# A change to a kernel

A Trainium2 kernel in Tile for eight cores. Each change is traced through the code before it is run; then its result is given, and at the end why.

## The inputs

From the reference program:

~~~python
D_MODEL = 1024
BATCH = 1
SEQ = 1024
DEPTH = 1
DEC_BATCH = 1
DEC_SEQ = 512
PAST_LEN = 128
HEAD_DIM = 64
DIFF_HEADS = 4
DIFF_QK_DIM = HEAD_DIM
DIFF_V_DIM = 2 * HEAD_DIM
GQA_HEADS = 8
GQA_KV_HEADS = 2
GQA_GROUP = GQA_HEADS // GQA_KV_HEADS
DIFF_WIDTH = DIFF_HEADS * DIFF_V_DIM
GQA_WIDTH = GQA_HEADS * HEAD_DIM
MIX_WIDTH = DIFF_WIDTH + GQA_WIDTH
COL_SIZES = (DIFF_HEADS * 2 * DIFF_QK_DIM,
             DIFF_HEADS * 2 * DIFF_QK_DIM,
             DIFF_HEADS * DIFF_V_DIM,
             GQA_HEADS * HEAD_DIM,
             GQA_KV_HEADS * HEAD_DIM,
             GQA_KV_HEADS * HEAD_DIM)
IN_COLS = sum(COL_SIZES)
SPLITS = [int(v) for v in np.cumsum(COL_SIZES)[:-1]]
ROPE_THETA = 500000.0
PARTIAL_ROPE_DIM = HEAD_DIM // 4
AXIAL_THETA = 10000.0
GRID_W = 64
Q_BLOCK = 128
N_MEM = 256
XATTN_HEADS = 4
XATTN_HEAD_DIM = D_MODEL // XATTN_HEADS
D_FF = 2816
CONV_WIDTH = 3
EPS = 1e-6
kernel_name = "hybrid_diff_gqa2d_memxattn_convffn_encoder"
~~~

The reference program's inputs, by name, type and shape, before any split over the cores:

~~~text
x_prompt: bfloat16 [1, 1024, 1024]
x_sample: bfloat16 [1, 512, 1024]
mem_prompt: bfloat16 [1, 256, 1024]
mem_sample: bfloat16 [1, 256, 1024]
norm_mix_g: bfloat16 [1, 1024]
w_in: bfloat16 [1, 1024, 2304]
lambda_q1: bfloat16 [1, 64]
lambda_k1: bfloat16 [1, 64]
lambda_q2: bfloat16 [1, 64]
lambda_k2: bfloat16 [1, 64]
diff_subln_g: bfloat16 [1, 128]
gqa_q_norm_g: bfloat16 [1, 64]
gqa_k_norm_g: bfloat16 [1, 64]
w_out: bfloat16 [1, 1024, 1024]
norm_xattn_g: bfloat16 [1, 1024]
norm_mem_g: bfloat16 [1, 1024]
w_xq: bfloat16 [1, 1024, 1024]
w_xkv: bfloat16 [1, 1024, 2048]
w_xo: bfloat16 [1, 1024, 1024]
norm_ffn_g: bfloat16 [1, 1024]
w_up: bfloat16 [1, 1024, 5632]
conv_w: bfloat16 [1, 3, 5632]
conv_b: bfloat16 [1, 5632]
w_down: bfloat16 [1, 2816, 1024]
final_norm_g: bfloat16 [1024]
~~~

## The kernel

This version passes the check below. Parts that the changes do not touch are left out, as marked.

~~~python
import math
from contextlib import ExitStack
import numpy as np
import concourse.bass as bass
from concourse import mybir
F32 = mybir.dt.float32
F32R = mybir.dt.float32r
BF = mybir.dt.bfloat16
F16 = mybir.dt.float16
A = mybir.AluOpType
AF = mybir.ActivationFunctionType
AX = mybir.AxisListType
EPS = 1e-6
NV = 4 * 129 + 2 * 65
def input_shard_spec():
    c = ("core_a", "core_b", "hbm")
    return {"x_prompt": (None, c, None), "x_sample": (None, c, None)}
def _rope(pos, dim, theta):
    inv = theta ** (-np.arange(0, dim, 2, dtype=np.float32) / np.float32(dim))
    ang = pos.astype(np.float32)[:, None] * inv[None, :].astype(np.float32)
    return np.cos(ang), np.sin(ang)
def _tables():
    tab = np.zeros((8, 128, 2, 160), np.float32)
    for c in range(8):
        own = c * 128 + np.arange(128)
        smp = np.concatenate([own[64:], c * 64 + np.arange(64)])
        for t, pos in enumerate((own, smp)):
            cp, sp = _rope(pos, 16, 500000.0)
            cr, sr = _rope(pos // 64, 32, 10000.0)
            cc, sc = _rope(pos % 64, 32, 10000.0)
            tab[c, :, t] = np.concatenate(
                [cp, cp, -sp, sp, cr, cr, cc, cc, -sr, sr, -sc, sc], axis=1
            )
    return tab.reshape(8 * 128, 320)
def kernel(tc, ins, outs):
    nc = tc.nc
    es = ExitStack()
    pid = nc.partition_id()
    G8 = [list(range(8))]
    pat = "R p f -> S p R f"
    w_in = ins["w_in"][0].rearrange("(k p) c -> p k c", p=128)
    def bc(ap, shape):
        return ap.to_broadcast(shape)
    with es:
        nc.scalar.preload_act_table_set("natural_log_exp_and_others")
        P0 = es.enter_context(tc.sbuf_pool(name="p0", bufs=1, reuse_waits="tile"))
        GPC = tc.sbuf_pool(name="gath", bufs=1, side="right", reuse_waits="tile")
        GP = GPC.__enter__()
        PA = tc.sbuf_pool(name="pa", bufs=1, reuse_waits="tile")
        pa = PA.__enter__()
        PSTC = tc.psum_pool(name="pst", bufs=1, reuse_waits="tile")
        pst = PSTC.__enter__()
        def psum(shape, dt, tag):
            return pst.tile(shape, dt, name=tag, tag=tag, bufs={"S": 4, "s2": 2, "m": 1, "o": 1}[tag])
        xs_in, xp_in = ins["x_sample"][0], ins["x_prompt"][0]
        xt = pa.tile([128, 2, 1024], BF, name="xt", tag="t4")
        vmix = pa.tile([8, 128], BF, name="vmix")
        idf = P0.tile([128, 128], F32, name="idf")
        idn = nc.inline_tensor(np.eye(128, dtype=np.float32), name="idn")
        wg = pa.tile([128, 8, 256], BF, name="wg", tag="w4")
        gqk = pa.tile([128, 2, 64], BF, name="gqk")
        nc.sync.dma_start(out=xt[:, 0, :], in_=xp_in[:, :])
        nc.scalar.dma_start(
            out=vmix[:], in_=ins["norm_mix_g"][0].rearrange("(k p) -> k p", p=128)
        )
        nc.sync.dma_start(out=xt[64:128, 1, :], in_=xs_in[:, :])
        nc.scalar.dma_start(out=idf[:], in_=idn[:, :])
        nc.sync.dma_start(out=wg[:], in_=w_in[:, :, 2048:2304])
        nc.scalar.dma_start(out=gqk[:, 0, :], in_=ins["gqa_k_norm_g"][0].partition_broadcast(128))
        nc.scalar.dma_start(out=gqk[:, 1, :], in_=ins["gqa_q_norm_g"][0].partition_broadcast(128))
        def load_in(c0):
            wst = pa.tile([128, 8, 512], BF, name="wst", tag="wst", bufs=3)
            nc.sync.dma_start(out=wst[:], in_=w_in[:, :, c0 : c0 + 512])
            return wst
        wgq = load_in(1536)
        wdk = load_in(512)
        tabd = nc.inline_tensor(_tables(), name="ropetab")
        tab = pa.tile([128, 2, 160], F32, name="tab")
        nc.gpsimd.dma_start(
            out=tab[:].rearrange("p t c -> p (t c)"), in_=tabd[bass.ds(pid * 128, 128), :]
        )
        wv = load_in(1024)
        vec1 = pa.tile([128, 128], BF, name="vec1")
        vec2 = pa.tile([88, 128], BF, name="vec2")
        row = 0
        for nm in ("norm_mem_g", "norm_xattn_g", "norm_ffn_g", "norm_mem_g"):
            nc.sync.dma_start(
                out=vec1[row : row + 8, :], in_=ins[nm][0].rearrange("(k p) -> k p", p=128)
            )
            row += 8
        nc.sync.dma_start(
            out=vec1[32:76, :], in_=ins["conv_b"][0].rearrange("(k p) -> k p", p=128)
        )
        nc.sync.dma_start(
            out=vec1[76:120, :], in_=ins["conv_w"][0, 2].rearrange("(k p) -> k p", p=128)
        )
        nc.sync.dma_start(
            out=vec1[120:128, :], in_=ins["norm_mem_g"][0].rearrange("(k p) -> k p", p=128)
        )
        nc.sync.dma_start(
            out=vec2[:], in_=ins["conv_w"][0, 0:2].rearrange("j (k p) -> (j k) p", p=128)
        )
        ktg = GP.tile([128, 8, 2, 192], F32R, name="ktg")
        ktd = GP.tile([128, 8, 8, 192], F16, name="ktd")
        vag = GP.tile([128, 8, 2, 130], F16, name="vag")
        vad = GP.tile([128, 8, 2, 516], F16, name="vad")
        qtP = GP.tile([128, 8, 128], F32R, name="qtP")
        qtS = GP.tile([128, 8, 64], F32R, name="qtS")
        qtd = GP.tile([128, 8, 192], F16, name="qtd")
        oneb = P0.tile([128, 128], BF, name="oneb")
        nc.vector.memset(oneb[:], 1.0)
        oneh = P0.tile([128, 128], F16, name="oneh")
        nc.vector.memset(oneh[:], 1.0)
        negh = P0.tile([1, 128], F16, name="negh")
        nc.vector.memset(negh[:], -1.0)
        epsT = P0.tile([128, 1], F32, name="epsT")
        nc.vector.memset(epsT[:], EPS)
        vmg = pa.tile([128, 2, 130], F16, name="vmg")
        nc.vector.memset(vmg[:], 1.0)
        vmd = pa.tile([128, 2, 516], F16, name="vmd")
        nc.vector.memset(vmd[:], 1.0)
        augk = [pa.tile([128, 8, 128], F16, name=f"aug{t}", tag=f"aug{t}") for t in range(2)]
        for t in range(2):
            nc.vector.memset(augk[t][:, :, 64:65], -1.0)
        nc.gpsimd.memset(ktg[64:128].bitcast(F32), 0.0)
        nc.gpsimd.memset(ktg[64:65].bitcast(F32), -1.0)
        nc.vector.memset(qtP[64:128].bitcast(F32), 0.0)
        nc.vector.memset(qtS[64:128].bitcast(F32), 0.0)
        idr = P0.tile([128, 128], F32R, name="idr")
        idh = P0.tile([128, 128], F16, name="idh")
        idb = P0.tile([128, 128], BF, name="idb")
        nc.vector.tensor_copy(idb[:], idf[:])
        nc.vector.tensor_copy(idr[:], idf[:])
        nc.vector.tensor_copy(idh[:], idf[:])
        def rsqrt_into(out, ssq, n, parts=128):
            nc.scalar.activation(out, ssq, AF.Ln, bias=epsT[0:parts], scale=1.0 / n)
            return nc.scalar.activation(out, out, AF.Exp, scale=-0.5)
        junk = pa.tile([128, 512], F32, name="junk", tag="gs")[:].bitcast(BF)
        st = pa.tile([128, 8], F32, name="st")
        rx = pa.tile([128, 2], F32, name="rx")
        nc.vector.memset(st[:], 1024.0)
        nc.scalar.activation(junk, xt[:, 0, :], AF.Square, accum_out=st[:, 0:1])
        nc.scalar.activation(
            junk[64:128], xt[64:128, 1, :], AF.Square, accum_out=st[64:128, 1:2]
        )
        rsqrt_into(rx[:], st[:, 0:2], 1024)
        rx8 = pa.tile([128, 2], F32, name="rx8")
        nc.vector.tensor_scalar(out=rx8[:], in0=rx[:], scalar1=0.125, scalar2=None, op0=A.mult)
        vecT = P0.tile([128, 216], F32, name="vecT")
        pv = psum([128, 8], BF, "S")
        nc.tensor.transpose(pv[:], vmix[:], idb[0:8, 0:8])
        nc.vector.tensor_copy(vecT[:, 0:8], pv[:])
        def gcol(base, k):
            return vecT[:, base + k : base + k + 1]
        xT = P0.tile([128, 8, 192], BF, name="xT")
        xgR = pa.tile([128, 8, 192], F32R, name="xgR")
        xgH = pa.tile([128, 8, 192], F16, name="xgH")
        for hf in range(2):
            px = psum([128, 4, 192], BF, "S")
            for kk in range(4):
                k = hf * 4 + kk
                nc.tensor.transpose(px[:, kk, 0:128], xt[:, 0, k * 128 : k * 128 + 128], idb[:])
                nc.tensor.transpose(
                    px[:, kk, 128:192], xt[64:128, 1, k * 128 : k * 128 + 128], idb[64:128, 64:128]
                )
            ks = slice(hf * 4, hf * 4 + 4)
            nc.vector.tensor_tensor(
                out=xgR[:, ks, :], in0=px[:],
                in1=bc(vecT[:, hf * 4 : hf * 4 + 4].unsqueeze(2), [128, 4, 192]), op=A.mult,
            )
            nc.scalar.activation(xT[:, ks, :], px[:], AF.Copy)
            nc.gpsimd.tensor_copy(xgH[:, ks, :], xgR[:, ks, :].bitcast(F32))
        wg32 = pa.tile([128, 8, 128], F32R, name="wg32")
        nc.vector.tensor_copy(wg32[:, 0:4, :], wg[:, 0:4, 0:128])
        nc.scalar.activation(wg32[:, 4:8, :], wg[:, 4:8, 0:128], AF.Copy)
        tA = pa.tile([128, 2, 2, 64], F32, name="tA")
        tB = pa.tile([128, 2, 2, 64], F32, name="tB")
        gk32 = pa.tile([128, 2, 64], F32, name="gk32")
        nc.gpsimd.tensor_copy(gk32[:, 0, :], gqk[:, 0, :])
        nc.gpsimd.tensor_scalar(
            out=gk32[:, 1, :], in0=gqk[:, 1, :], scalar1=0.125, scalar2=None, op0=A.mult
        )
        for w in range(2):
            for t in range(2):
                nc.gpsimd.tensor_tensor(
                    out=tA[:, t, w, :], in0=tab[:, t, 32:96], in1=gk32[:, w, :], op=A.mult
                )
                gsw = gk32[:, w, :].rearrange("p (b s i) -> p b s i", b=2, s=2)
                tbv = tB[:, t, w, :].rearrange("p (b s i) -> p b s i", b=2, s=2)
                tsn = tab[:, t, 96:160].rearrange("p (b s i) -> p b s i", b=2, s=2)
                for s in range(2):
                    nc.gpsimd.tensor_tensor(
                        out=tbv[:, :, s, :], in0=tsn[:, :, s, :], in1=gsw[:, :, 1 - s, :], op=A.mult
                    )
        CE = "vpavpavp"
        def cast_w(src):
            out = []
            for hf in range(2):
                w32 = pa.tile([128, 4, 512], F32R, name="w32", tag="w32", bufs=2)
                for kk in range(4):
                    k = hf * 4 + kk
                    e = CE[k]
                    if e == "v":
                        nc.vector.tensor_copy(w32[:, kk, :], src[:, k, :])
                    elif e == "p":
# ... lines 206 to 209 left out
            return out
        def lhs(x, k, t):
            return x[:, k, 0:128] if t == 0 else x[:, k, 64:192]
        def proj(w, x, t, ps):
            for k in range(8):
                nc.tensor.matmul(ps, lhsT=lhs(x, k, t), rhs=w[k], start=k == 0, stop=k == 7)
        def gqa_norm_rope(ps, t, w, n, out):
            y = pa.tile([128, 512], F32, name="gy", tag="gy", bufs=3)[:, 0 : n * 64]
            sq = pa.tile([128, 512], F32, name="gs", tag="gs")[:, 0 : n * 64]
            ss = pa.tile([128, 8], F32, name="gss", tag="gss", bufs=2)[:, 0:n]
# ... lines 220 to 243 left out
        def diff_tok(w32, t, sc, with_lo, aug):
            pg = psum([128, 512], F32, "s2")
            proj(w32, xgR, t, pg[:])
            y = pa.tile([128, 512], F32, name="dy", tag="gy", bufs=3)
            nc.scalar.activation(y[:], pg[:], AF.Copy, scale=sc)
            y3 = y[:].rearrange("p (h d) -> p h d", d=64)
            ra = pa.tile([128, 8, 16], F32, name="ra", tag="ra", bufs=2)
            rb = pa.tile([128, 8, 16], F32, name="rb", tag="rb", bufs=2)
# ... lines 252 to 267 left out
            else:
                nc.gpsimd.tensor_copy(aug[:, :, 65:128], y3[:, :, 0:63])
        def diff_transpose(augs, dst):
            for hf in range(2):
                pt = psum([128, 4, 192], F16, "S")
# ... lines 273 to 278 left out
                if hf == 0:
                    nc.vector.tensor_copy(dst[:, 0:4, :], pt[:])
                else:
                    nc.scalar.activation(dst[:, 4:8, :], pt[:], AF.Copy)
        cc_cm = tc.collective(
            replica_groups=G8,
            shared_outs=[ktg[0:64], ktd[:], vag[:], vad[:]],
            sems=4,
        )
        cc = cc_cm.__enter__()
        def gather(i, dst, src):
            cc.remote_dma_broadcast_einops(
                dst.rearrange("p r a b -> p r (a b)"), src.rearrange("p a b -> p (a b)"),
                remote_sem=cc.sems[i], repeat=pat,
            )
        wq32 = cast_w(wgq)
        gkr = pa.tile([128, 2, 128], F32R, name="gkr")
# ... lines 296 to 308 left out
        gqr = pa.tile([128, 2, 512], F32R, name="gqr", tag="t4")
# ... lines 310 to 314 left out
        kgm = pa.tile([64, 2, 192], F32R, name="kgm")
# ... lines 316 to 326 left out
        wkv = pa.tile([128, 8, 2, 128], BF, name="wkv", tag="w4")
        wx = ins["w_xkv"][0].rearrange("(k p) c -> p k c", p=128)
        mtt = pa.tile([128, 4, 1024], BF, name="mtt", tag="wst", bufs=3)
# ... lines 330 to 334 left out
        for i in range(2):
            nc.sync.dma_start(out=wkv[:, :, i, :], in_=wx[:, :, bass.ds(pid * 128 + i * 1024, 128)])
        lamv = pa.tile([128, 4, 64], BF, name="lamv")
        for i, nm in enumerate(("lambda_q1", "lambda_k1", "lambda_q2", "lambda_k2")):
            nc.sync.dma_start(out=lamv[:, i, :], in_=ins[nm][0].partition_broadcast(128))
        subg = P0.tile([128, 128], BF, name="subg")
# ... lines 341 to 359 left out
        for t in range(2):
# ... lines 361 to 368 left out
            if t == 0:
                kdm = pa.tile([128, 8, 192], F16, name="kdm")
                diff_transpose(augk, kdm)
                gather(2, ktd[:], kdm[:])
        gather(3, vad[:], vmd[:])
        for i, dst in enumerate((ktg[0:64], vag[:], ktd[:], vad[:])):
            cc.wait_inc(cc.sems[i], 16, acquire=[dst])
        cc_cm.__exit__(None, None, None)
        ATC = tc.sbuf_pool(name="att", bufs=2, side="right", reuse_waits="tile")
        at = ATC.__enter__()
        oT = P0.tile([128, 8, 192], F16, name="oT")
        ktgs = at.tile([128, 2, 512], F32R, name="ktgs", bufs=1)
        ktds = at.tile([128, 8, 512], F16, name="ktds", bufs=1)
        odall = at.tile([128, 2, 2, 128], F32, name="odall", bufs=1)
# ... lines 383 to 390 left out
        sub8 = at.tile([128, 128], F32, name="sub8", bufs=1)
        nc.gpsimd.tensor_scalar(out=sub8[:], in0=subg[:], scalar1=0.8, scalar2=None, op0=A.mult)
        mxa = at.tile([128, 24], BF, name="mxa", bufs=1)
        def rowmax(cols, n):
            pm = pst.tile([1, 512], F32, name="pm", tag="m")
            for i in range(n):
                nc.tensor.matmul(
                    pm[:, i * 128 : i * 128 + 128],
                    lhsT=mxa[:, cols + i : cols + i + 1],
                    rhs=idb[:],
                    start=True,
                    stop=True,
                )
            return pm
        mxp = at.tile([128, 12, 2], F32, name="mxp", bufs=1)
        def stile(i, hf, lhsT, rhs):
            S = psum([128, 512], F32, "S")
            nc.tensor.matmul(S[:], lhsT=lhsT, rhs=rhs, start=True, stop=True)
            nc.vector.tensor_reduce(out=mxp[:, i, hf : hf + 1], in_=S[:], axis=AX.X, op=A.max)
        def spass_g(g):
# ... lines 411 to 424 left out
            for u in range(2):
                h = g * 4 + 2 * u
                S = psum([128, 512], F32, "S")
# ... lines 428 to 441 left out
        def pv_g(g):
            Pt = [at.tile([128, 4, 512], F16, name="P", tag="P", bufs=3) for _ in range(2)]
            P = [Pt[j // 4][:, j % 4, :] for j in range(8)]
# ... lines 445 to 454 left out
            Ps = at.tile([128, 4, 256], F16, name="Ps", tag="Ps")
# ... lines 456 to 469 left out
            O = pst.tile([128, 6, 65], F32, name="O", tag="o")
# ... lines 471 to 489 left out
            rec = at.tile([128, 6], F32, name="rec", tag="rec")
            nc.vector.reciprocal(rec[:], O[:, :, 64])
            on = at.tile([128, 6, 64], F16, name="on", tag="on")
# ... lines 493 to 495 left out
            for u in range(2):
                kt = 4 + 2 * g + u
                po = pst.tile([128, 256], F16, name="po", tag="m")
# ... lines 499 to 505 left out
        def spass_d(h):
# ... lines 507 to 518 left out
            S = psum([128, 512], F32, "S")
# ... lines 520 to 539 left out
        def pv_d(h):
            P = at.tile([128, 2, 8, 128], F16, name="P", tag="P", bufs=3)
# ... lines 542 to 557 left out
            Ps = at.tile([128, 4, 2, 64], F16, name="Ps", tag="Ps")
            s2 = pst.tile([128, 4, 2, 64], F32, name="s2", tag="s2", bufs=2)
# ... lines 560 to 569 left out
            O = pst.tile([128, 3, 129], F32, name="O", tag="o")
# ... lines 571 to 588 left out
            rec = at.tile([128, 3], F32, name="rec", tag="recd")
            recn = at.tile([128, 3], F32, name="recn", tag="recn")
# ... lines 591 to 594 left out
            t1 = at.tile([128, 2, 128], F32, name="t1", tag="t1", bufs=1)
# ... lines 596 to 608 left out
            sq = at.tile([128, 2, 128], F32, name="sq", tag="sq", bufs=1)
            ss = at.tile([128, 2], F32, name="ss", tag="ss")
# ... lines 611 to 615 left out
            oh = at.tile([128, 2, 128], F16, name="oh", tag="oh")
# ... lines 617 to 621 left out
            po = pst.tile([128, 192], F16, name="po", tag="m")
# ... lines 623 to 627 left out
        augq = [pa.tile([128, 8, 128], F16, name=f"aug{t}", tag=f"aug{t}") for t in range(2)]
# ... lines 629 to 637 left out
        lp = pa.tile([128, 2, 64], F32, name="lp")
        ls = pa.tile([128, 2], F32, name="ls")
# ... lines 640 to 642 left out
        le = pa.tile([128, 2], F32, name="le")
        nlam = P0.tile([128, 1], F32, name="nlam")
# ... lines 645 to 649 left out
        mT = pa.tile([128, 8, 512], F16, name="mT", tag="wst", bufs=3)
        rm = pa.tile([128, 4], F32, name="rm")
        junk2 = pa.tile([128, 512], F32, name="junk2", tag="gs")[:].bitcast(BF)
# ... lines 653 to 655 left out
        dg = pa.tile([128, 4, 128], F16, name="dg")
# ... lines 657 to 673 left out
        mine = P0.tile([128, 1024], F16, name="mine")
# ... lines 675 to 699 left out
        WP = es.enter_context(tc.sbuf_pool(name="wproj", bufs=7, reuse_waits="tile"))
        def load_half(pool, nm, hf):
            w = pool.tile([128, 4, 1024], BF, name="w8", tag="w8")
            nc.sync.dma_start(
                out=w[:],
                in_=ins[nm][0, hf * 512 : hf * 512 + 512, :].rearrange("(k p) c -> p k c", p=128),
            )
            return [w[:, k, :] for k in range(4)]
        def load_proj(nm, order=(0, 1)):
            parts = {hf: load_half(WP, nm, hf) for hf in order}
            return parts[0] + parts[1]
        wu = ins["w_up"][0].rearrange("(k p) c -> p k c", p=128)
        def load_up(pool, c):
            w = pool.tile([128, 2, 8, 256], BF, name="w8", tag="w8")
            for i in range(2):
                nc.sync.dma_start(out=w[:, i], in_=wu[:, :, i * 2816 + c * 256 : i * 2816 + c * 256 + 256])
            return w
        def load_dn(pool, c):
            n = 4 if c < 5 else 2
            w = pool.tile([128, 4, 1024], BF, name="w8", tag="w8")
            nc.sync.dma_start(
                out=w[:, 0:n, :],
                in_=ins["w_down"][0, c * 512 : c * 512 + n * 128, :].rearrange("(k p) c -> p k c", p=128),
            )
            return [w[:, k, :] for k in range(n)]
        mall = P1.tile([128, 8, 1024], F16, name="mall")
        ccx = tc.collective(replica_groups=G8, shared_outs=[mall[:]], sems=1)
        cm = ccx.__enter__()
        cm.remote_dma_broadcast_einops(mall[:], mine[:], remote_sem=cm.sems[0], repeat=pat)
        cm.wait_inc(cm.sems[0], 16, acquire=[mall[:]])
        ccx.__exit__(None, None, None)
        w_out = load_proj("w_out", (1, 0))
# ... lines 732 to 734 left out
        x1T = P1.tile([128, 8, 192], F32, name="x1T")
        fing = P1.tile([128, 1024], BF, name="fing")
# ... lines 737 to 741 left out
        def accumulate(pool, w, src, order):
            pgs = [pool.tile([128, 2, 256], F32, name="S", tag="S", bufs=4) for _ in range(4)]
# ... lines 744 to 754 left out
        def finish(pool, sb, pgs, w, src, k, prev, nxt, hg, gbase):
# ... lines 756 to 760 left out
            pss = pool.tile([128, 192], F32, name="pss", tag="m")
            for q in range(4):
# ... lines 763 to 766 left out
                sqt = sb.tile([128, 2, 192], BF, name="sqt", tag="sqt", bufs=2)
# ... lines 768 to 782 left out
            r = sb.tile([128, 192], F32, name="r", tag="r")
            r2_last[0] = rsqrt_into(r[:], pss[:], 1024)
            return r
        hg = P1.tile([128, 8, 192], F16, name="hg")
# ... lines 787 to 789 left out
        nc.vector.tensor_scalar(out=r1[:], in0=r1[:], scalar1=0.0625, scalar2=None, op0=A.mult)
        PSTC.__exit__(None, None, None)
        ATC.__exit__(None, None, None)
        GPC.__exit__(None, None, None)
        W2C = tc.sbuf_pool(name="w2", bufs=8, side="right", reuse_waits="tile")
        W2 = W2C.__enter__()
        for c in range(1, 9):
            ups[c] = load_up(W2, c)
        XPC = tc.sbuf_pool(name="xp", bufs=2, side="right", reuse_waits="tile")
        xp = XPC.__enter__()
        PSXC = tc.psum_pool(name="psx", bufs=1, reuse_waits="tile")
        psx = PSXC.__enter__()
        qx = xp.tile([128, 8, 192], F16, name="qx", bufs=1)
        ox = xp.tile([128, 8, 192], F16, name="ox", bufs=1)
        oxb = xp.tile([128, 8, 4], F16, name="oxb", bufs=1)
        mk = mall[:, :, 0:512]
        mv = mall[:, :, 512:1024].rearrange("p s (m c) -> p s m c", c=128)
        mrow = xp.tile([1, 4, 192], F16, name="mrow", bufs=1)
        for h in range(4):
            pq = psx.tile([128, 2, 256], F32, name="S", tag="S", bufs=4)
            for i in range(2):
                dt = 2 * h + i
                for k in range(8):
                    nc.tensor.matmul(
                        pq[:, i, 0:192], lhsT=w_xq[k][:, dt * 128 : dt * 128 + 128], rhs=hg[:, k, :],
                        start=k == 0, stop=k == 7,
                    )
            nc.vector.tensor_tensor(
                out=qx[:, 2 * h : 2 * h + 2, :], in0=pq[:, :, 0:192],
                in1=bc(r1[:].unsqueeze(1), [128, 2, 192]), op=A.mult,
            )
            Sx = psx.tile([128, 2, 256], F32, name="Sx", tag="x", bufs=3)
            for i in range(2):
                nc.tensor.matmul(
                    Sx[:, 0, :], lhsT=qx[:, 2 * h + i, 0:128], rhs=mk[:, 2 * h + i, 0:256],
                    start=i == 0, stop=i == 1,
                )
            for i in range(2):
                nc.tensor.matmul(
                    Sx[0:64, 1, :], lhsT=qx[:, 2 * h + i, 128:192], rhs=mk[:, 2 * h + i, 256:512],
                    start=i == 0, stop=i == 1,
                )
            mc = xp.tile([128, 2], BF, name="mc", tag="mc")
            nc.vector.tensor_reduce(out=mc[:, 0:1], in_=Sx[:, 0, :], axis=AX.X, op=A.max)
            nc.vector.tensor_reduce(out=mc[0:64, 1:2], in_=Sx[0:64, 1, :], axis=AX.X, op=A.max)
            pr = psx.tile([1, 192], F32, name="pr", tag="m")
            nc.tensor.matmul(pr[:, 0:128], lhsT=mc[:, 0:1], rhs=idb[:], start=True, stop=True)
            nc.tensor.matmul(
                pr[:, 128:192], lhsT=mc[0:64, 1:2], rhs=idb[0:64, 0:64], start=True, stop=True
            )
            nc.scalar.activation(mrow[:, h, :], pr[:], AF.Copy)
        for h in range(4):
            s2 = psx.tile([128, 2, 192], F32, name="s2x", tag="x", bufs=3)
            nc.tensor.matmul(
                s2[:], lhsT=negh[:], rhs=bc(mrow[:, h : h + 1, :], [1, 2, 192]),
                start=True, stop=False, skip_group_check=True,
            )
            for mt in range(2):
                for i in range(2):
                    last = mt == 1 and i == 1
                    nc.tensor.matmul(
                        s2[:, mt, 0:128], lhsT=mk[:, 2 * h + i, mt * 128 : mt * 128 + 128],
                        rhs=qx[:, 2 * h + i, 0:128], start=False, stop=False, skip_group_check=True,
                    )
                    nc.tensor.matmul(
                        s2[:, mt, 128:192], lhsT=mk[:, 2 * h + i, 256 + mt * 128 : 256 + mt * 128 + 128],
                        rhs=qx[:, 2 * h + i, 128:192], start=False, stop=last, skip_group_check=True,
                    )
            px_ = xp.tile([128, 2, 192], F16, name="px_", tag="px_")
            nc.scalar.activation(px_[:], s2[:], AF.Exp)
            psm = psx.tile([128, 192], F32, name="psm", tag="m")
            for mt in range(2):
                nc.tensor.matmul(psm[:], lhsT=oneh[:], rhs=px_[:, mt, :], start=mt == 0, stop=mt == 1)
            rs = xp.tile([128, 192], F32, name="rs", tag="rs")
            nc.scalar.activation(rs[:], psm[:], AF.Ln)
            nc.scalar.activation(rs[:], rs[:], AF.Exp, scale=-1.0)
            pox = psx.tile([128, 2, 192], F32, name="pox", tag="x", bufs=3)
            for i in range(2):
                for c0, n, b in ((0, 128, 0), (128, 64, 2)):
                    for mt in range(2):
                        nc.tensor.matmul(
                            pox[:, i, c0 : c0 + n], lhsT=mv[:, 2 * h + i, b + mt, :],
                            rhs=px_[:, mt, c0 : c0 + n], start=mt == 0, stop=mt == 1,
                        )
            nc.vector.tensor_tensor(
                out=ox[:, 2 * h : 2 * h + 2, :], in0=pox[:],
                in1=bc(rs[:].unsqueeze(1), [128, 2, 192]), op=A.mult,
            )
            for i, c in enumerate((0, 127, 128, 191)):
                nc.gpsimd.tensor_copy(oxb[:, 2 * h : 2 * h + 2, i], ox[:, 2 * h : 2 * h + 2, c])
        ups[9] = load_up(WP, 9)
        ups[10] = load_up(WP, 10)
        dn = []
        for c in range(6):
            dn += load_dn(WP, c)
        x1b = xp.tile([128, 8, 4], F32, name="x1b", bufs=1)
        for i, c in enumerate((0, 127, 128, 191)):
            nc.gpsimd.tensor_copy(x1b[:, :, i], x1T[:, :, c])
        x2T = xp.tile([128, 8, 192], F32, name="x2T", bufs=1)
        hT = P1.tile([128, 8, 196], F16, name="hT")
        hall = P1.tile([128, 10, 4, 8], F16, name="hall")
        nc.gpsimd.memset(hall[:, 0], 0.0)
        nc.gpsimd.memset(hall[:, 9], 0.0)
        pgs = accumulate(psx, w_xo, ox, tuple(range(8)))
        pb = psx.tile([128, 8, 4], F32, name="pb", tag="x", bufs=3)
        for dt in range(8):
            for k in range(8):
                nc.tensor.matmul(
                    pb[:, dt, :], lhsT=w_xo[k][:, dt * 128 : dt * 128 + 128], rhs=oxb[:, k, :],
                    start=k == 0, stop=k == 7,
                )
        nb = xp.tile([128, 8, 4], F32, name="nb", bufs=1)
        sqb = xp.tile([128, 8, 4], BF, name="sqb", bufs=1)
        rb = xp.tile([128, 4], F32, name="rbx", bufs=1)
        hb = xp.tile([128, 4, 8], F16, name="hb", bufs=1)
        nc.vector.tensor_tensor(out=nb[:], in0=pb[:], in1=x1b[:], op=A.add)
        nc.vector.tensor_tensor(out=sqb[:], in0=nb[:], in1=nb[:], op=A.mult)
        psb = psx.tile([128, 4], F32, name="psb", tag="x", bufs=3)
        for k in range(8):
            nc.tensor.matmul(psb[:], lhsT=oneb[:], rhs=sqb[:, k, :], start=k == 0, stop=k == 7)
        rsqrt_into(rb[:], psb[:], 1024)
        nc.vector.tensor_tensor(
            out=nb[:], in0=nb[:], in1=bc(vecT[:, 16:24].unsqueeze(2), [128, 8, 4]), op=A.mult
        )
        nc.vector.tensor_tensor(
            out=hb[:].rearrange("p a k -> p k a"), in0=nb[:],
            in1=bc(rb[:].unsqueeze(1), [128, 8, 4]), op=A.mult,
        )
        hdst = hall[:, 1:9].rearrange("p r a b -> p r (a b)")
        with tc.collective(replica_groups=G8, shared_outs=[hdst], sems=1) as c2:
            c2.remote_dma_broadcast_einops(
                hdst, hb[:].rearrange("p a b -> p (a b)"), remote_sem=c2.sems[0], repeat=pat
            )
            r2 = finish(psx, xp, pgs, w_xo, ox, 7, x1T, x2T, hg, 16)
            for k0 in range(0, 8, 2):
                ks = slice(k0, k0 + 2)
                nc.vector.tensor_tensor(
                    out=hT[:, ks, 1:129], in0=hg[:, ks, 0:128],
                    in1=bc(r2[:, 0:128].unsqueeze(1), [128, 2, 128]), op=A.mult,
                )
                nc.gpsimd.tensor_tensor(
                    out=hT[:, ks, 131:195], in0=hg[:, ks, 128:192],
                    in1=bc(r2[:, 128:192].unsqueeze(1), [128, 2, 64]), op=A.mult,
                )
            c2.wait_inc(c2.sems[0], 16, acquire=[hdst])
        for col, off, which in ((0, 0, 1), (129, 2, 0), (130, 0, 3), (195, 2, 2)):
            nc.vector.tensor_copy(
                hT[:, :, col : col + 1].rearrange("p k o -> p o k"),
                hall[:, bass.ds(pid + off, 1), which, :],
            )
        x2h = P1.tile([128, 8, 192], F16, name="x2h")
        nc.gpsimd.tensor_copy(x2h[:], x2T[:])
        with tc.issue_after(r2_last[0].ins):
            nc.scalar.preload_act_table_set("silu_and_others")
        PSXC.__exit__(None, None, None)
        XPC.__exit__(None, None, None)
        FSC = tc.sbuf_pool(name="fs", bufs=2, side="right", reuse_waits="tile")
        FS = FSC.__enter__()
        PSFC = tc.psum_pool(name="psf", bufs=1, reuse_waits="tile")
        psf = PSFC.__enter__()
        def conv(pu, ct):
            t0 = FS.tile([128, 194], F32, name="t0", tag="t0")
            nc.scalar.activation(
                t0[:], pu[:, 1:195], AF.Identity, bias=gcol(32, ct), scale=gcol(172, ct)
            )
            t1 = FS.tile([128, 194], F32, name="t1", tag="t1f")
            nc.vector.scalar_tensor_tensor(
                out=t1[:], in0=pu[:, 0:194], scalar=gcol(128, ct), in1=t0[:], op0=A.mult, op1=A.add
            )
            t2 = FS.tile([128, 194], F32, name="t2", tag="t2f", bufs=4)
            nc.vector.scalar_tensor_tensor(
                out=t2[:], in0=pu[:, 2:196], scalar=gcol(76, ct), in1=t1[:], op0=A.mult, op1=A.add
            )
            return t2
        acs = FS.tile([128, 22, 194], F16, name="acs", bufs=1)
        for ft in range(22):
            w = ups[ft // 2]
            f = ft % 2
            cv = []
            for i in range(2):
                pu = psf.tile([128, 196], F32, name="pu", tag="pu", bufs=8)
                for k in range(8):
                    nc.tensor.matmul(
                        pu[:], lhsT=w[:, i, k, f * 128 : f * 128 + 128], rhs=hT[:, k, :],
                        start=k == 0, stop=k == 7,
                    )
                cv.append(conv(pu, i * 22 + ft))
            sa = FS.tile([128, 194], F32, name="sa", tag="sa")
            silu = nc.scalar.activation(sa[:], cv[0][:], AF.Silu)
            nc.gpsimd.tensor_tensor(out=acs[:, ft, :], in0=sa[:], in1=cv[1][:], op=A.mult)
        with tc.issue_after(silu.ins):
            nc.scalar.preload_act_table_set("natural_log_exp_and_others")
        tc.no_sync_barrier()
        PSFC.__exit__(None, None, None)
        PSDC = tc.psum_pool(name="psd", bufs=1, reuse_waits="tile")
        psf = PSDC.__enter__()
        yo = FS.tile([128, 2, 1024], BF, name="yo", bufs=1)
        yf = FS.tile([128, 512], F32, name="yf", bufs=1)
        ya = [W2.tile([128, 8, 512], BF, name="w8", tag="w8") for _ in range(2)]
        ys_ = [W2.tile([64, 8, 512], BF, name="w8", tag="w8") for _ in range(2)]
        yps = [psf.tile([128, 512], F32, name=f"yp{i}") for i in range(2)]
        ss = FS.tile([128, 4], F32, name="fss", bufs=1)
        jk = FS.tile([128, 512], BF, name="jk", tag="jk")
        for hf in range(2):
            sl = slice(hf * 512, hf * 512 + 512)
            for dt in range(4 * hf, 4 * hf + 4):
                nc.tensor.matmul(
                    yps[hf][:, dt % 4 * 128 : dt % 4 * 128 + 128], lhsT=x2h[:, dt, 0:128], rhs=idh[:],
                    start=dt % 4 == 0, stop=False, skip_group_check=True,
                )
            for ft in range(22):
                nc.tensor.matmul(
                    yps[hf][:], lhsT=acs[:, ft, 0:128], rhs=dn[ft][:, sl],
                    start=False, stop=ft == 21, skip_group_check=True,
                )
            nc.scalar.activation(jk[:], yps[hf][:], AF.Square, accum_out=ss[:, hf : hf + 1])
            if hf == 0:
                nc.vector.tensor_tensor(out=yf[:], in0=yps[hf][:], in1=fing[:, sl], op=A.mult)
        nc.vector.tensor_tensor(out=ss[:, 2:3], in0=ss[:, 0:1], in1=ss[:, 1:2], op=A.add)
        rsqrt_into(ss[:, 3:4], ss[:, 2:3], 1024)
        nc.scalar.activation(yo[:, 0, 0:512], yf[:], AF.Copy, scale=ss[:, 3:4])
        nc.vector.scalar_tensor_tensor(
            out=yo[:, 0, 512:1024], in0=yps[1][:], scalar=ss[:, 3:4], in1=fing[:, 512:1024],
            op0=A.mult, op1=A.mult,
        )
        ccm = tc.collective(
            replica_groups=G8, shared_outs=[ya[0][:], ya[1][:], ys_[0][:], ys_[1][:]], sems=4
        )
        c3 = ccm.__enter__()
        for hf in range(2):
            c3.remote_dma_broadcast_einops(
                ya[hf][:], yo[:, 0, hf * 512 : hf * 512 + 512], remote_sem=c3.sems[hf], repeat=pat
            )
        yst = psf.tile([128, 8, 64], F32, name="yst")
        for dt in range(8):
            for ft in range(22):
                nc.tensor.matmul(
                    yst[:, dt, :], lhsT=dn[ft][:, dt * 128 : dt * 128 + 128], rhs=acs[:, ft, 130:194],
                    start=ft == 0, stop=ft == 21,
                )
        ysb = FS.tile([128, 8, 64], F32, name="ysb", bufs=1)
        yt = psf.tile([64, 1024], F32, name="yt")
        for hf in range(2):
            ks = slice(hf * 4, hf * 4 + 4)
            nc.vector.tensor_tensor(out=ysb[:, ks, :], in0=yst[:, ks, :], in1=x2h[:, ks, 128:192], op=A.add)
            for dt in range(hf * 4, hf * 4 + 4):
                nc.tensor.transpose(yt[:, dt * 128 : dt * 128 + 128], ysb[:, dt, :], idf[:])
        ss2 = FS.tile([64, 4], F32, name="fss2", bufs=1)
        jk2 = FS.tile([64, 512], BF, name="jk2", tag="jk2")
        for hf in range(2):
            nc.scalar.activation(
                jk2[:], yt[:, hf * 512 : hf * 512 + 512], AF.Square, accum_out=ss2[:, hf : hf + 1]
            )
        nc.vector.tensor_tensor(out=ss2[:, 2:3], in0=ss2[:, 0:1], in1=ss2[:, 1:2], op=A.add)
        rsqrt_into(ss2[:, 3:4], ss2[:, 2:3], 1024, 64)
        for hf in range(2):
            sl = slice(hf * 512, hf * 512 + 512)
            nc.vector.scalar_tensor_tensor(
                out=yo[0:64, 1, sl], in0=yt[:, sl], scalar=ss2[:, 3:4], in1=fing[0:64, sl],
                op0=A.mult, op1=A.mult,
            )
            c3.remote_dma_broadcast_einops(
                ys_[hf][:], yo[0:64, 1, sl], remote_sem=c3.sems[2 + hf], repeat=pat
            )
        for hf in range(2):
            c3.wait_inc(c3.sems[hf], 16, acquire=[ya[hf][:]])
        for hf in range(2):
            c3.wait_inc(c3.sems[2 + hf], 16, acquire=[ys_[hf][:]])
        ccm.__exit__(None, None, None)
        o0 = outs[0][0].rearrange("(r p) c -> p r c", p=128)
        o1 = outs[1][0].rearrange("(r p) c -> p r c", p=64)
        for hf in range(2):
            nc.sync.dma_start(out=o0[:, :, hf * 512 : hf * 512 + 512], in_=ya[hf][:])
        for hf in range(2):
            nc.sync.dma_start(out=o1[:, :, hf * 512 : hf * 512 + 512], in_=ys_[hf][:])
        PSDC.__exit__(None, None, None)
        FSC.__exit__(None, None, None)
        W2C.__exit__(None, None, None)
~~~

## The check

Each version is built for the chip and then run in the instruction-level simulator with its race detector on. The run must end, and the outputs must be finite and agree with the reference within bounds. A version can fail by a data race, a semaphore race, a deadlock, NaN or inf, wrong values, a read of memory that it has not written, or a refusal by the build. The simulator fills memory that was never written with NaN and refuses most reads of bytes that still belong to an earlier tile. Tile gives a tile its slot at its first write; tiles of one tag take their slots in the order in which the code first writes them, while other ready work may be reordered; a deadlock over slots is found when the kernel is built. The race detector takes semaphore waits and drains, with what follows from them, as order. Queue order serves between TensorE's matmuls and transposes, except in the row-tile case below; on another engine it does not order a compute instruction's write after an earlier compute instruction's read, whatever the distance. It also counts as data races, when nothing orders them, two engines on one PSUM bank and 32-partition quadrant, reads included; two matmuls from different row tiles of one tiling mode into one bank and quadrant; and two Pool instructions in which different Q7 cores both read or both write the same 16 partitions, the cores being counted from each operand's start partition. A wait on an engine's compute instruction covers its earlier compute instructions. Most reads of SBUF or PSUM bytes last written under another tensor's name are refused, padding included.

## Change 1, to the kernel above

~~~diff
--- before.py
+++ after.py
@@ -2,6 +2,8 @@
 from contextlib import ExitStack
 import numpy as np
 import concourse.bass as bass
+from concourse.libnrt import PhysicalAddress
+from concourse.replica_groups import get_dma_mask_from_physical, logical_to_physical_core_id
 from concourse import mybir
 F32 = mybir.dt.float32
 F32R = mybir.dt.float32r
@@ -1016,10 +1018,30 @@
             replica_groups=G8, shared_outs=[ya[0][:], ya[1][:], ys_[0][:], ys_[1][:]], sems=4
         )
         c3 = ccm.__enter__()
-        for hf in range(2):
-            c3.remote_dma_broadcast_einops(
-                ya[hf][:], yo[:, 0, hf * 512 : hf * 512 + 512], remote_sem=c3.sems[hf], repeat=pat
-            )
+        def to_rank0(pieces):
+            for arm in tc.SwitchCoreId([mybir.EngineType.Pool], n=512):
+                rank = arm.logical % 8
+                base = arm.logical - rank
+                dst = logical_to_physical_core_id(base, arm.node_id_4)
+                pa0 = PhysicalAddress.from_phys(dst, node_id=arm.node_id_4)
+                mask = get_dma_mask_from_physical(arm.pa.phys, dst)
+                for sem, buf, piece in pieces:
+                    c3.remote_dma(
+                        buf[:, rank, :], piece, remote_sem=sem, pid=pa0.pnc,
+                        routing_id=pa0.rid, dma_engine_mask=mask,
+                    )
+                if rank == 0:
+                    total = sum(
+                        bin(
+                            get_dma_mask_from_physical(
+                                logical_to_physical_core_id(base + r, arm.node_id_4), dst
+                            )
+                        ).count("1")
+                        for r in range(8)
+                    )
+                    for sem, buf, piece in pieces:
+                        c3.wait_inc(sem, total, acquire=[buf[:]])
+        to_rank0([(c3.sems[hf], ya[hf], yo[:, 0, hf * 512 : hf * 512 + 512]) for hf in range(2)])
         yst = psf.tile([128, 8, 64], F32, name="yst")
         for dt in range(8):
             for ft in range(22):
@@ -1048,13 +1070,7 @@
                 out=yo[0:64, 1, sl], in0=yt[:, sl], scalar=ss2[:, 3:4], in1=fing[0:64, sl],
                 op0=A.mult, op1=A.mult,
             )
-            c3.remote_dma_broadcast_einops(
-                ys_[hf][:], yo[0:64, 1, sl], remote_sem=c3.sems[2 + hf], repeat=pat
-            )
-        for hf in range(2):
-            c3.wait_inc(c3.sems[hf], 16, acquire=[ya[hf][:]])
-        for hf in range(2):
-            c3.wait_inc(c3.sems[2 + hf], 16, acquire=[ys_[hf][:]])
+        to_rank0([(c3.sems[2 + hf], ys_[hf], yo[0:64, 1, hf * 512 : hf * 512 + 512]) for hf in range(2)])
         ccm.__exit__(None, None, None)
         o0 = outs[0][0].rearrange("(r p) c -> p r c", p=128)
         o1 = outs[1][0].rearrange("(r p) c -> p r c", p=64)
~~~

### Trace

1. Inventory.
   - Hunk 1 adds imports of `PhysicalAddress`, `get_dma_mask_from_physical` and `logical_to_physical_core_id`.
   - Hunk 2 replaces two broadcasts into `ya[0]`, `ya[1]` with `to_rank0`, a Pool switch of 512 arms. Each arm sends one piece per buffer to one destination core and, when `rank == 0`, waits on `c3.sems[0]` and `c3.sems[1]`.
   - Hunk 3 removes the broadcasts into `ys_[0]`, `ys_[1]` and all four waits. A second `to_rank0` covers `c3.sems[2]` and `c3.sems[3]`.
   - Pools, tags, tile shapes, PSUM tiles and output DMAs are unaltered.

2. Names and shapes. `mybir` is imported, and `bin` and `sum` are plain Python. `buf` is the tile object, so `buf[:, rank, :]` on `ya[hf]` of [128, 8, 512] is [128, 512]. It meets `yo[:, 0, hf * 512 : hf * 512 + 512]`, also [128, 512], BF on both sides. On `ys_[hf]` of [64, 8, 512] the slice is [64, 512], and `yo[0:64, 1, ...]` matches. All operands are SBUF, which a DMA may touch. Indices run from rank 0 to rank 7 within the size-8 axis.

3. Destination by hand.
   - For logical core 0, `rank = 0` and `base = 0`; `dst` is the physical core of logical 0, so the core sends to itself.
   - For logical core 3, `rank = 3`, `base = 0`, with the same `dst` and slot `[:, 3, :]`.
   - For logical core 7, the slot is `[:, 7, :]`.
   - For logical core 8 of a further group, `rank = 0` and `base = 8`.

   Within one group every arm names the group's first core. Eight disjoint slots fill that core's `ya[hf]` completely, so no two senders write the same bytes.

4. Semaphore counts. The old code waited for 16 after a broadcast. The new one waits for `total`, the sum over r = 0..7 of the bits set in each sender's mask to `dst`. The senders use `get_dma_mask_from_physical(arm.pa.phys, dst)`, the same function with its own physical core as source. If each selected engine posts one increment, which agrees with the Trainium skill's DMA page on completion counting, the sum equals all arrivals. Each buffer has its own semaphore, so a later buffer's arrivals cannot fill an earlier wait. How `remote_dma` treats a mask internally is unseen, but nothing printed contradicts the count.

5. Does the early wait on rank 0 make a cycle? Rank 0's Pool stops in the first switch until all eight ranks send their halves. Those sends need `yo[:, 0, ...]`, made by `nc.scalar.activation(yo[:, 0, 0:512], ...)` and the VectorE `scalar_tensor_tensor`. Neither depends on anything that rank 0's Pool does after the first switch. Between the two calls the work is TensorE, VectorE and ScalarE: `yst`, `ysb`, `yt`, `ss2`, `yo[0:64, 1]`. No peer needs anything from rank 0's second switch to finish its first send. No cycle appears.

6. Ordering of the senders' reads. `yo` is a one-buffer tile written before each switch. The second call reads `yo[0:64, 1, ...]`, while the first reads plane 0, so they use different bytes. Nothing rewrites either plane later. The removal of the interleaving in the `hf` loop costs overlap only.

7. Removed waits. Formerly every core ran `c3.wait_inc(c3.sems[hf], 16, acquire=[ya[hf][:]])` and the same for `ys_`. Now these exist only under `if rank == 0`. On rank 0 they precede the output DMAs through `acquire=[buf[:]]`. On ranks 1 to 7 there is no wait and no acquire at all.

8. Who writes `ya` on rank 3? Its arm names `buf[:, 3, :]` as the destination address, but `pid=pa0.pnc` and `routing_id=pa0.rid` direct the bytes to the first core. No other rank targets rank 3. No local instruction writes `ya` or `ys_` either; their only printed uses are the `shared_outs` declaration, the sends, the waits and the output DMAs. So all eight slots of rank 3's `ya[0]`, `ya[1]`, `ys_[0]` and `ys_[1]` stay unwritten under those names.

9. Who reads them there? The lines `nc.sync.dma_start(out=o0[:, :, hf * 512 : hf * 512 + 512], in_=ya[hf][:])` and the `o1` pair stand outside the switch, with no rank condition. Rank 3 therefore reads all 8 × 512 elements per partition of each `ya`, and likewise of `ys_`.

10. What lies in those bytes? `W2` has `bufs=8` under tag `w8`, and `for c in range(1, 9)` filled all eight slots with `load_up` tiles of 2 × 8 × 256 × 2 = 8192 bytes per partition. `ya` of 8 × 512 × 2 = 8192 bytes takes a reused slot. The bytes on rank 3 are then `w_up` weights last written under an earlier tile's name. In the passing code the broadcast with `repeat=pat` from every rank overwrote all eight slots on every core before the wait. That cover is gone on seven cores.

11. Could declaring `shared_outs=[ya[0][:], ...]` count as a write? It declares where arrivals may land; no data arrives on ranks 1 to 7. Were the bytes merely reset, the output DMA would still read unwritten memory. Were the reading tolerated, outputs on those ranks would hold stale weights. Only a check restricted to rank 0, with the other cores' reads unpoliced, would pass this.

12. PSUM and compute races. Moving the Pool work touches no PSUM, and no new Pool compute instruction writes partitions. The unrelated banks `yst`, `yt`, `yps` keep their old users. Nothing arises here.

13. Weighing. Rank 0 looks sound: disjoint slots, matched totals and waits before its reads. On ranks 1 to 7 the unconditional output DMAs read slots whose bytes belong to earlier `w_up` tiles and never receive data. This holds on every schedule. It is expected to appear first as a refused read of another tile's bytes, ahead of any output comparison. The remaining doubt is whether non-zero ranks are policed at that read.

Verdict before the run: it reads memory that it has not written, or goes out of bounds (chance of passing: 24 in 100).

### Result

The version read memory that it had not written, or went out of bounds.

~~~text
concourse.bass_interp.WorkerFailure: Worker process crashed during simulation: 4 (exit code 1), 5 (exit code 1), 6 (exit code 1), 7 (exit code 1), 8 (exit code 1)
Worker 4 raised RuntimeError: Attempt to read data for sbuf tensor w8_2805 (id: 365) accessed memory that's potentially conflicting with
- w8_1549 (line 715, id: 162)
(The other workers' errors are in this exception's `raised`, and on stderr.)
~~~

## Why change 1 failed

Another version passed the same check. Against the failing version:

~~~diff
--- before.py
+++ after.py
@@ -989,6 +989,8 @@
         yf = FS.tile([128, 512], F32, name="yf", bufs=1)
         ya = [W2.tile([128, 8, 512], BF, name="w8", tag="w8") for _ in range(2)]
         ys_ = [W2.tile([64, 8, 512], BF, name="w8", tag="w8") for _ in range(2)]
+        for t in (*ya, *ys_):
+            nc.vector.memset(t[:], 0.0)
         yps = [psf.tile([128, 512], F32, name=f"yp{i}") for i in range(2)]
         ss = FS.tile([128, 4], F32, name="fss", bufs=1)
         jk = FS.tile([128, 512], BF, name="jk", tag="jk")
~~~

The message names a read of tensor `w8_2805` that touches bytes still belonging to `w8_1549`. The new sends go only to the group's first core: `pid=pa0.pnc` and `routing_id=pa0.rid` come from `dst`, made from `base`. So on ranks 1 to 7 nothing writes `ya` or `ys_`. The removed broadcasts with `repeat=pat` had filled all eight slots on every core.

The output lines `nc.sync.dma_start(out=o0[...], in_=ya[hf][:])` and the `o1` pair stand outside the switch and run on every core. `W2` has `bufs=8` under tag `w8`, already used by `ups[c] = load_up(W2, c)`, so the read meets bytes of an earlier `w8` tile. Line 715, which the message gives for `w8_1549`, lies in `load_up`, so that tile holds up-projection weights. The message names no instruction, but the repair below touches only `ya` and `ys_`, and the printed code reads those tiles only in these output DMAs.

The repair, `for t in (*ya, *ys_): nc.vector.memset(t[:], 0.0)`, gives the four tiles a local write, so the DMAs read defined zeros. It silences the check: seven cores still output no result, only zeros, and the version passed.

By the code, a chip would send stale bytes from those seven cores to their `outs`; rank 0's data would be unaffected by this fault. Whether that harms a run depends on whether the other cores' outputs are used, which the printed code does not settle. The rule on earlier tiles' bytes is the checker's.

The trace in hindsight. Steps 8 to 10 decided it: no writer on ranks 1 to 7, an unconditional output read, and slots reused from `load_up`. One step states a false fact, and one needs narrowing.

Step 5: "Rank 0's Pool stops in the first switch until all eight ranks send their halves." By default `wait_inc` executes nothing and holds no engine; later accesses to the `acquire` buffers wait for the count. Its conclusion of no cycle stands.

Step 7: "On ranks 1 to 7 there is no wait and no acquire at all" holds inside the arms only. After the join the output DMAs wait for the largest count that any arm announced, and the join makes up that count on the other ranks. That wait brings no bytes, so the fault remains.

Step 10's weights are borne out, since the message's line 715 lies in `load_up`. Step 4 rested on a guess about `remote_dma` counts; the repaired version kept those lines and passed in the simulator. The failure on five workers settles the doubt of steps 11 and 13: reads on other ranks than 0 are policed. The pass shows that zeros there satisfy the check.

To carry over. When a broadcast to every core becomes a send to one core, check on each other core every read of the receive buffers outside the rank condition, and who now writes those bytes there.
